# A change to a kernel

A Trainium2 kernel in raw Bass. Each change is traced through the code before it is run; then its result is given, and at the end why.

## The inputs

From the reference program:

~~~python
D_MODEL = 1024
BATCH = 1
SEQ = 256
DEPTH = 2
DEC_BATCH = 8
DEC_SEQ = 4
PAST_LEN = 1024
PAGE_SIZE = 128
HEAD_DIM = 64
ROT_DIM = HEAD_DIM // 4
ROPE_THETA = 500000.0
NORM_EPS = 1e-6
SCALE = HEAD_DIM ** -0.5
NEG_INF = -1e30
TINY = 1e-30
FORCE = 1e9
DIL_PATTERNS = ((128, 1), (512, 4), (2048, 16))
N_DIL = len(DIL_PATTERNS)
A_HEADS = 8
A_KV = 2
A_REP = A_HEADS // A_KV
A_WIDTH = A_HEADS * HEAD_DIM
A_QBLOCK = 128
B_WIDTH = D_MODEL // 2
CONV_W = 3
C_HEADS = 8
C_KV = 2
C_REP = C_HEADS // C_KV
C_WIDTH = C_HEADS * HEAD_DIM
CMP_LEN = 32
CMP_STRIDE = 16
CMP_HIDDEN = 2 * HEAD_DIM
SLC_BLOCK = 64
SLC_TOP = 16
WIN_C = 512
BAND = 128
C_QBLOCK = 64
N_NSA_ROWS = 4
N_BRANCH = 3
IN_NAMES = tuple(n for n, _ in IN_SPLITS)
IN_OFFSETS = tuple(int(v) for v in np.cumsum([w for _, w in IN_SPLITS])[:-1])
N_IN = sum(w for _, w in IN_SPLITS)
kernel_name = 'hybrid_dilated_conv_nsa_decoder_step'
~~~

The reference program's inputs, by name, type and shape:

~~~text
x_prompt: float32 [1, 256, 1024]
x_sample: float32 [8, 4, 1024]
cache_dil1_kv: float32 [2, 8, 128, 2, 2, 64]
cache_dil4_kv: float32 [2, 8, 512, 2, 2, 64]
cache_dil16_kv: float32 [2, 8, 1024, 2, 2, 64]
cache_win_kv: float32 [2, 8, 512, 2, 2, 64]
state_conv: float32 [2, 8, 2, 512]
cache_nsa_kv: float32 [2, 80, 128, 4, 2, 64]
page_table: int32 [8, 8]
norm_g: float32 [2, 1024]
w_in: float32 [2, 1024, 9752]
conv_w: float32 [2, 3, 512]
cmp_pe_k: float32 [2, 32, 64]
cmp_pe_v: float32 [2, 32, 64]
cmp_wk1: float32 [2, 2048, 128]
cmp_wk2: float32 [2, 128, 64]
cmp_wv1: float32 [2, 2048, 128]
cmp_wv2: float32 [2, 128, 64]
w_up_a: float32 [2, 512, 1024]
w_up_b: float32 [2, 512, 1024]
w_up_c: float32 [2, 512, 1024]
w_out: float32 [2, 1024, 1024]
final_norm_g: float32 [1024]
~~~

## The kernel

This version passes the check below. Parts that the changes do not touch are left out, as marked.

~~~python
import concourse.bass as bass
from concourse import mybir
import collections
import itertools
import numpy as np
FP32 = mybir.dt.float32
BF16 = mybir.dt.bfloat16
I32 = mybir.dt.int32
R32 = mybir.dt.float32r
ALU = mybir.AluOpType
ACT = mybir.ActivationFunctionType
AX = mybir.AxisListType
P = 128
D_MODEL = 1024
KT = D_MODEL // P
DEPTH = 2
SEQ = 256
REQ = 8
NEW = 4
NS = REQ * NEW
T = SEQ + NS
# ... lines 22 to 28 stand in the diff
HD = 64
HALF_ROT = 8
THETA = 500000.0
KV = 2
REP = 4
HEADS = KV * REP
# ... lines 35 to 43 left out
NCS = (PAST - CMP_LEN) // CMP_STRIDE + 1
NBLK = PAST // SLC
NPH = (REQ * PAGES * 5) // 4
D1, D4, D16, WIN = 128, 512, 1024, 512
K16 = D16 // 16 * NEW
HB = 2
RB = REQ // HB
PARTS = (P, P, NS)
TOK0 = (0, P, 2 * P)
G_TOK = 7
KEYED = ("d1", "d4", "d16", "win", "slc")
NK = len(KEYED)
VW = NK * P
VCOL = {n: P * i for i, n in enumerate(KEYED)}
A_TYPES = ("d1", "d4", "d16")
STEP = 4
CLASS = SEQ // STEP
# ... lines 61 to 63 left out
TILES = [("k", t) for t in KEYED] + [("cmp", 0), ("cmp", 1)] + [("q", t, r) for t in range(4) for r in range(REP)] + \
        [("v", t) for t in KEYED]
V_SLC = TILES.index(("v", "slc"))
V_FIRST, K_SLC = TILES.index(("v", "d1")), TILES.index(("k", "slc"))
# ... lines 68 to 82 left out
    at, out = 0, {}
# ... lines 84 to 88 left out
    layer = 0
def of_layer(key, layer):
    return (Now.layer if layer is None else layer, key)
class Signal:
    def __init__(self, nc, name, keys, by=1):
        self.sem, self.by, self.name = nc.alloc_semaphore(name), by, name
        self.place = {k: i + 1 for i, k in enumerate(keys)}
        assert len(self.place) == len(keys), name
        self.raised = 0
    def inc(self, key, layer=None):
        self.raised += 1
        assert self.place[of_layer(key, layer)] == self.raised, (self.name, key)
        return self.sem, self.by
    def at(self, key, layer=None):
        return self.sem, self.by * self.place[of_layer(key, layer)]
class Ring:
    def __init__(self, nc, name, keys, n, by=1, parts=lambda key: 1, free=True, first=0, given=(), restart=False,
# ... lines 106 to 108 left out
        self.full = [nc.alloc_semaphore(f"{name}{b}_full") for b in range(n)]
        self.free = [nc.alloc_semaphore(f"{name}{b}_free") for b in range(n)] if free else None
        self.released = set()
        self.slot, self.nth, self.fills, self.last = {}, {}, {}, {}
# ... lines 113 to 121 left out
    def buf(self, key, layer=None):
        return self.slot[of_layer(key, layer)]
    def fill(self, key, layer=None):
        return self.full[self.buf(key, layer)], self.by
    def is_full(self, key, layer=None):
        return self.full[self.buf(key, layer)], self.by * self.fills[of_layer(key, layer)]
    def release(self, key):
        k = of_layer(key, None)
        assert k not in self.released, k
        self.released.add(k)
        return self.free[self.slot[k]], 1
    def is_free(self, key):
        return self.free[self.buf(key)], self.nth[of_layer(key, None)] - 1
    def is_used(self, key, layer=None):
        return self.free[self.buf(key, layer)], self.nth[of_layer(key, layer)]
    def before(self, key):
        return self.last[of_layer(key, None)]
def wait(eng, sem_value):
    if sem_value[1] > 0:
        eng.wait_ge(*sem_value)
def by_class(z):
    lead = " ".join("pqr"[0:len(z.shape) - 1])
    return z.rearrange(f"{lead} (m c) -> {lead} c m", c=STEP)
# ... lines 145 to 159 left out
def steps(layer):
# ... lines 161 to 167 left out
    for i in range(len(TILES)):
# ... lines 169 to 171 left out
        if i == 0 and layer:
            out += [of_tile("split", 2), of_tile("round", 3), of_tile("split", 3), ("root",), ("rots",)]
        elif 0 < i < 4:
            out += tile_splits(*({2: (6,), 3: (7,)}, {1: (4, 5), 2: (6,), 3: (7,)})[layer].get(i, ()))
        elif i:
            if (layer, i) == (0, 4):
# ... lines 178 to 184 stand in the diff
                out.append((kind, NORM_AT[z]))
        if i in ROPE_AT:
            out.append(("rope",) + ROPE_AT[i])
        if i == TILES.index(("cmp", 1)):
            out.append(("pairs",))
    units, feats = prompt_units(), list(FEATS)
    out += [("vturn", 1), ("vturn", 2), ("gc",), ("score", units[0]), ("vturn", 3), ("vturn", 0)]
# ... lines 192 to 195 left out
    def ahead(kind):
        return [(kind, ("feat", n // 4), n % 4) for n in itertools.islice(coming[kind], 1)]
    pieces = [(hb, kind, bp, lh) for hb in range(HB) for kind in range(2) for bp in range(2) for lh in range(2)]
# ... lines 199 to 205 stand in the diff
        if i:
            out.append(("score", u))
        out += {14: [("pv", units[12])], 15: [("pv", units[13])]}.get(i, [])
# ... lines 209 to 211 left out
        out += [("exp", u)] + next_feat() + second("round") + late + [("scale", u)] + second("split") + [("gct",)] * (i == 0)
# ... lines 213 to 282 left out
    for layer in range(DEPTH):
# ... lines 284 to 291 left out
def trunk_program(nc, a, o):
    ALL = program_steps()
    STEPS = [s for layer, s in ALL if layer == 0]
    LAYERS = range(DEPTH)
# ... lines 296 to 312 left out
    ident = sb("ident", [P, P])
# ... lines 314 to 336 left out
    v_prompt = kvp[:, 0:2 * VW].rearrange("p (t n) -> p t n", t=2)
    v_new, v_stack = kvp[0:NS, 3968:3968 + VW], kvp[0:3 * NS, 3968:3968 + P]
# ... lines 339 to 346 left out
    g_hid, g_hidp, g_hidt = [old[:, 2820 + 64 * i:2820 + 64 * i + 2 * KV * NCP] for i in range(3)]
    w_gc = sb("w_gc", [P, KT, 32])
    gct = sb("gct", [P, 3, 24])
# ... lines 350 to 360 stand in the diff
    qTC = sb("qTC", [P, REP, SEQ])
    kT = sb("kT", [P, NK, SEQ])
    ktf = kT[:, :, :].rearrange("p t n -> p (t n)")
    kcr, kct = ktf[:, 0:256], ktf[:, 256:512]
    kTn = sb("kTn", [P, NK, NS])
# ... lines 366 to 381 left out
    rnB, total = short[:, KT * T:(KT + 1) * T], short[:, (KT + 1) * T:(KT + 1) * T + 3 * P]
# ... lines 383 to 401 left out
    ysb = old[:, 1874:1874 + n_ext]
    ustate = sb("ustate", [P, WT, 2 + REQ * 2])
# ... lines 404 to 409 stand in the diff
    w2 = sb("w2", [P, 2, HD])
    pe_c = sb("pe_c", [P, 2, 16])
    pe_b = sb("pe_b", [P, 2])
    kcz = sb("kcz", [P, KV, 32])
    PTc = [sb(f"PTc{hb}", [P, P]) for hb in range(HB)]
    small = sb("small", [P, 256])
    def col(at, n=1):
        return small[:, at:at + n]
    rn, eps = col(0, 3), col(3)
    rn_class, rn_tile = col(44, STEP), col(48, 2)
# ... lines 420 to 430 left out
    least, which, hitv, dropv = col(173), col(174), col(176, 16), col(192, 16)
    sgt = sb("sgt", [P, HB, 3, HEADS])
    ps = [nc.alloc_psum_tensor(f"bank{i}", [P, 512], FP32) for i in range(8)]
# ... lines 434 to 437 left out
    for layer, s in ALL:
# ... lines 439 to 441 left out
        elif k in ("proj", "gc", "feat", "gkc", "kc", "vc", "gate", "up", "down", "imp", "impsum") and not in_turn_bank(s):
# ... lines 443 to 463 left out
    PJ = Ring(nc, "proj_bank", pj_keys, 2)
    TR = Ring(nc, "turn_bank", tr_keys, 2)
# ... lines 466 to 468 left out
    pj = lambda k: ps[PJ.buf(k)]
    tr = lambda k: ps[2 + TR.buf(k)]
# ... lines 471 to 487 left out
    for hb in range(HB):
# ... lines 489 to 501 left out
    def bigb(k, big=big):
        if k in up_keys:
            return big[2][:, 2048 * UW.buf(k):2048 * (UW.buf(k) + 1)]
        return big[ring_of(k).buf(k)][:, :]
# ... lines 506 to 523 left out
    def split_part(z, k, q):
        n = z.shape[1] // 4
        return z[:, n * q:n * (q + 1)]
# ... lines 527 to 534 left out
    page_keys = sum([both("cmp", which, hb) for hb in range(HB) for which in range(2)], []) + both("slc", 0, 0) + \
        both("slc", 0, 1) + both("slc", 1, 0) + both("slc", 1, 1)
    PAGE_PLACES = [paged[0], paged[1], big[0]]
    PAGE_SLOTS = {("cmp", 0, 0): 1, ("cmp", 1, 0): 0, ("cmp", 0, 1): 1, ("cmp", 1, 1): 0, ("slc", 0, 0): 2,
# ... lines 539 to 546 stand in the diff
    def page_parts(piece):
        hb, kind, bp, lh = piece
        low = piece_rows(paged_r[PAGE_SLOTS[("cmp", kind, hb)]], piece)
        high = page_high[PIECES.index(piece) % 2].rearrange("p (m n) -> p m n", m=16)
        return [z.rearrange("p m (l n) -> p m l n", l=4) for z in (high, low)]
    def piece_rows(z, piece):
        _, _, bp, lh = piece
        rows = z[:, 2048 * bp:2048 * (bp + 1)].rearrange("p (m n) -> p m n", m=16)
# ... lines 555 to 561 left out
    sig = lambda name, keys, by=1: Signal(nc, name, layered(keys), by)
# ... lines 563 to 568 left out
    inverted = Signal(nc, "norm_factor_ready", all_of("root"))
# ... lines 570 to 605 left out
    dchain = nc.alloc_semaphore("dve_link")
    stored, stored_new = nc.alloc_semaphore("prompt_stored"), nc.alloc_semaphore("new_stored")
    copied = nc.alloc_semaphore("caches_copied")
    x_in = [nc.alloc_semaphore(f"x{i}_in") for i in range(KT // 2)]
    first_rounded, first_split = (Signal(nc, "first_rows_" + z, all_of("first")) for z in ("rounded", "split"))
    FIRST_ROWS = ((0, 1), (1, 2), (2, 3), (3, 4), (4, 6), (6, 8))
    first_in = [nc.alloc_semaphore(f"first_rows{i}_in") for i in range(len(FIRST_ROWS))]
# ... lines 613 to 622 stand in the diff
    tanhs = [s for s in STEPS if s[0] == "gate" or (s[0] == "feat" and s[1][0] == "z")]
    tanh_slot = {s: i % 4 for i, s in enumerate(tanhs)}
    def tanh_free(s):
# ... lines 626 to 628 left out
        before = tanhs[i - 4]
# ... lines 630 to 647 left out
        before = PTR.before(key)
        return pt_used(*before) if before else (None, 0)
    def big_used(layer, key):
        kind = key[0]
# ... lines 652 to 664 left out
        kind, which, hb, h = key
# ... lines 666 to 678 left out
    SMASKED = {"d4": [(0, 0, D4, "sd4", 0, "A", 0)], "mix": [(S_MIX, 0, MIX, "smix%d", 0, "A", 1)],
               "win": [(S_WIN, 0, WIN, "swin", 0, "win", 0)], "cmp": [(S_CMP, 0, NCS, "smisc%d", 2 * NS, "cmp", 0)],
               "new": [(S_WNEW, 0, NS, "smisc%d", 0, "win", 1), (S_SNEW, NS, NS, "smisc%d", NS, "slc", 2)]}
    def conv_window(y):
        return y[:, SEQ + 2:SEQ + 2 + 6 * REQ].rearrange("p (b t) -> p b t", t=6)
    CONSTS = [(rot_c[:, :], a["rot_c"]), (rot_s[:, :], a["rot_s"]), (ident[:, :], a["ident"])]
    LATE = [(page_no[:, :], a["page_table"]), (identb[:, :], a["identb"]), (masks[:, :], a["masks"]),
            (blk_c[:, :], a["blk_c"]), (blk_s[:, :], a["blk_s"]), (overlap[:, :], a["overlap"]), (group_sum[:, :], a["group_sum"]),
            (same_q[:, :], a["same_q"]), (pick[:, :, :], a["pick"]), (row_head[:, :], a["row_head"]),
# ... lines 688 to 696 stand in the diff
            queue.wait_ge(*big_used(Now.layer, split_keys[which - 2]))
        elif key[0:3] == ("slc", 0, 0):
            queue.wait_ge(*big_used(Now.layer, ("kA", 1)))
        elif key[0:3] == ("slc", 1, 0):
# ... lines 701 to 703 left out
        for i in page_share(key, z):
            b, g = divmod(i, PAGES)
            src = a["pool"][Now.layer, bass.ds(numbers[hb][i], 1), :, which + 2 * (kind == "slc"), :]
            queue.dma_start(request_pages(key, b)[:, g, :], src.rearrange("a p n -> (a p) n")).then_inc(*PG[z].fill(key))
    with nc.Block() as block:
        @block.sync
        def _(sp):
            Now.layer = 0
            def load_x(i):
                sp.dma_start(x[:, 2 * i:2 * i + 2, :], a["x"][:, 2 * i:2 * i + 2, :]).then_inc(x_in[i], 16)
            def load_first(i):
                cols = slice(512 * FIRST_ROWS[i][0], 512 * FIRST_ROWS[i][1])
                sp.dma_start(bigb(("tok", 0))[:, cols], a["w_first"][:, cols]).then_inc(first_in[i], 16)
# ... lines 717 to 730 left out
            for dst, src in CONSTS:
                sp.dma_start(dst, src).then_inc(const_in, 16)
            for layer in LAYERS:
# ... lines 734 to 739 stand in the diff
                    src = old[layer, b, NEW:n, :].rearrange("n c -> (n c)").rearrange("(s e) -> s e", s=16)
                    dst = new[layer, b, 0:n - NEW, :].rearrange("n c -> (n c)").rearrange("(s e) -> s e", s=16)
                    sp.dma_start(dst, src).then_inc(copied, 16)
                for key in loads:
                    if (layer, key) == (0, ("feat", 0)):
                        numbers = page_numbers(sp, 1)
                    at_key = {("vA", 0): both("cmp", 0, 0), ("kA", 1): both("cmp", 1, 0), ("vA", 1): both("cmp", 0, 1),
                              ("win", 1): both("cmp", 1, 1),
                              ("gate", 0, 0): both("slc", 0, 0) + both("slc", 0, 1) + [("slc", 1, 0, 0)],
                              ("up", 0, 0): [("slc", 1, 0, 1)] + both("slc", 1, 1)}
# ... lines 750 to 757 stand in the diff
                        sp.wait_ge(*pages_used(layer, ("slc", 1, 0, 1)))
                        sp.dma_start(x[:, :, :], a["x"] if layer == 0 else x_kept).then_inc(x_back, 16)
                    for user in place_used_by(layer, key):
                        sp.wait_ge(*big_used(*user))
# ... lines 762 to 772 left out
                    if kind == "tok":
                        dst, src = buf[:, :], a["w_tok"][layer, key[1]]
                    elif kind == "feat":
                        dst, src = buf[:, :], a["w_feat"][layer, key[1]]
                    elif kind == "kA":
                        dst, src = buf[:, 0:RB * 896], a["k_a"][layer, key[1]]
                    elif kind == "vA":
                        dst, src = buf[:, 0:RB * 896], a["v_a"][layer, key[1]]
                    elif kind == "win":
                        dst, src = buf[:, :], a["kv_win"][layer, key[1]]
                    elif kind == "gate":
                        dst, src = buf[:, :], a["w_gate"][layer, key[1], key[2]]
                    elif kind == "up":
                        dst, src = buf, a["w_up"][layer, key[1], key[2]]
# ... lines 787 to 793 stand in the diff
                        while layer_loads:
                            sp.dma_start(*layer_loads.pop(0)).then_inc(layer_in.sem, 16)
                    if key == ("feat", 5):
                        sp.wait_ge(*SC.is_full(("score", ("A", 1, REP - 1), KV - 1)))
                        sp.dma_start(long[:, :], a["w1"][layer]).then_inc(*w1_in.inc("all"))
# ... lines 799 to 804 left out
            for i in range(KT // 2):
                sp.wait_ge(y_ready, i + 1)
                sp.dma_start(o["y"][:, 2 * i:2 * i + 2, :], xnT[:, 2 * i:2 * i + 2, :]).then_inc(y_out, 16)
            sp.wait_ge(copied, 16 * DEPTH * len(copies))
            sp.wait_ge(y_out, 16 * (KT // 2))
        @block.gpsimd
        def _(pool):
            pool.wait_ge(*BIG.is_full(("tok", 2), 0))
            for dst, src in LATE:
                pool.dma_start(dst, src).then_inc(late_in, 16)
            numbers = page_numbers(pool, 0)
            def store(dst, src, done=stored_new):
                pool.dma_start(dst, src).then_inc(done, 16)
                return 1
            n_stores, n_new = 0, 0
            for layer, s in ALL:
                Now.layer = layer
                k = s[0]
                if (layer, s) == (1, ("root",)):
                    pool.wait_ge(*PJ.is_used(("down", 1, 3), 0))
                    pool.dma_start(x_kept, x[:, :, :]).then_inc(x_stored, 16)
                elif s == ("rope", "k", 0, 1):
# ... lines 827 to 832 stand in the diff
                elif s == ("vturn", 0):
# ... lines 834 to 840 stand in the diff
                    nk = P * (u[1] + 1)
                    pool.wait_ge(*weighed.at(u))
                    for z in range(2):
# ... lines 844 to 847 left out
                elif k == "pages":
                    if s[1] == 1:
                        pool.wait_ge(*u_state.at("all"))
# ... lines 851 to 855 left out
            pool.wait_ge(stored_new, 16 * n_new)
        @block.tensor
        def _(pe):
            mm = nc.tensor.matmul
# ... lines 860 to 871 left out
            def transposes(key, parts):
                wait(pe, TR.is_free(key))
                for i, (out, in_) in enumerate(parts):
                    n = in_.shape[0]
                    last = nc.tensor.transpose(out, in_, ident[0:n, 0:n])
                last.then_inc(*TR.fill(key))
# ... lines 878 to 880 left out
            for layer, s in ALL:
                Now.layer = layer
                k = s[0]
                if k == "root":
                    pe.wait_ge(set_up, 7)
                    wait(pe, TR.is_free(s))
                    if layer < DEPTH:
                        pe.wait_ge(*summed.at(("square", KT - 1)))
                        mm(tr(s)[:, 0:T], ones[:, :], total[:, 0:T], start=True, stop=True).then_inc(*TR.fill(s))
                        continue
                    pe.wait_ge(*summed.at(("square", KT - 2)))
                    for n, part in enumerate((total, squared_x[(KT - 1) % 2])):
                        if n:
                            pe.wait_ge(*squared.at(("square", KT - 1)))
                        for tt in range(3):
                            last = mm(tr(s)[:, tt:tt + 1], part[:, P * tt:P * (tt + 1)], ones[:, 0:1],
                                      start=(n == 0 and tt == 0), stop=(n == 1), skip_group_check=True)
                    last.then_inc(*TR.fill(s))
# ... lines 899 to 912 stand in the diff
                    for tt, n in enumerate(PARTS):
                        last = mm(tr(s)[:, P * tt:P * tt + n], rn[:, tt:tt + 1].to_broadcast([P, P]), ident[:, 0:n],
                                  start=True, stop=True, skip_group_check=True)
# ... lines 916 to 931 left out
                elif k == "proj":
# ... lines 933 to 935 left out
                    wait(pe, PJ.is_free(s))
# ... lines 937 to 940 left out
                elif k == "gc":
                    wait(pe, PJ.is_free(s))
                    pe.wait_ge(*gc_scaled.at("all"))
# ... lines 944 to 948 left out
                elif k == "gct":
# ... lines 950 to 952 left out
                    wait(pe, TR.is_free(s))
                    for tt in range(3):
                        last = mm(tr(s)[:, 32 * tt:32 * tt + 24], gcT_padded[:, P * tt:P * (tt + 1)],
                                  group_sum[:, :], start=True, stop=True, skip_group_check=True)
                    last.then_inc(*TR.fill(s))
                elif k == "vturn":
                    j = s[1]
# ... lines 960 to 975 stand in the diff
                    wait(pe, PJ.is_free(s))
                    if i == 0:
# ... lines 978 to 980 left out
                    precise(pj(s)[:, 0:T], lambda c: (wh[:, c, :], wl[:, c, :]),
                            lambda c: (xnT_high[:, c, :], xnT_low[:, c, :]), KT, item, q4).then_inc(*PJ.fill(s))
                elif k == "score":
# ... lines 984 to 988 left out
                    for g in range(KV):
                        wait(pe, SC.is_free(s + (g,)))
                    head_rows = [slice(HD * g, HD * (g + 1)) for g in range(KV)]
                    if br == "A":
                        for t in range(3):
                            for h in range(2):
                                mine = slice(P * qt + CLASS * h, P * qt + CLASS * (h + 1))
# ... lines 996 to 1017 left out
                elif k == "pvs":
# ... lines 1019 to 1021 left out
                    wait(pe, O.is_free(okey))
                    heads = ob(okey)[:, :].rearrange("p (r n) -> p r n", r=REP)
                    for i, (t, kb) in enumerate(unit_chunks(last_unit)):
                        for h in range(2 if t == "d4 and d16" else 1):
                            for g in range(KV):
                                rows = slice(HD * g, HD * (g + 1))
                                if t == "d4 and d16":
                                    mine = slice(CLASS * h, CLASS * (h + 1))
# ... lines 1030 to 1032 left out
                                else:
                                    vals = VCOL[t] + HD * g
                                    last = mm(heads[rows, :, :], v_prompt[:, kb, vals:vals + HD],
                                              four_heads[:, KV * i + g, :, :], start=(i == 0), stop=False,
                                              skip_group_check=True)
                    last.then_inc(*(O.fill(okey) if br == "A" else pv_done.inc(s)))
                elif k == "pv":
# ... lines 1040 to 1043 left out
                    if r == 0:
                        wait(pe, O.is_free(okey))
# ... lines 1046 to 1052 left out
                elif k == "ghid":
                    pe.wait_ge(*w1_in.at("all"))
                    pe.wait_ge(*paired.at("all"))
                    wait(pe, PJ.is_free(s))
# ... lines 1057 to 1076 left out
                elif k == "gates":
                    pe.wait_ge(*TR.is_used(("gct",)))
                    wait(pe, PJ.is_free(s))
                    for hb in range(HB):
                        last = mm(pj(s)[:, 32 * hb:32 * hb + 24], pick[:, hb, :], gct[:, 2, :], start=True, stop=True,
                                  skip_group_check=True)
                    last.then_inc(*PJ.fill(s))
                elif k == "cscore":
# ... lines 1085 to 1088 left out
                    mm(sc(s)[:, 0:256], identb[:, :], masks[:, m0:m1], start=True, stop=False,
                       skip_group_check=True)
# ... lines 1091 to 1146 left out
                elif k == "sscore":
                    _, hb, what = s
                    wait(pe, SC.is_free(s))
# ... lines 1150 to 1152 left out
                    elif what == "win":
                        pe.wait_ge(*BIG.is_full(("win", hb)))
# ... lines 1155 to 1179 left out
                    else:
                        z = int(what[-1])
                        for pg in PG:
                            for h in range(2):
                                pe.wait_ge(*pg.is_full(("slc", 0, hb, h)))
# ... lines 1185 to 1192 left out
                elif k == "imp":
                    hb = s[1]
                    pe.wait_ge(*TR.is_used(("cmpt", hb)))
                    wait(pe, PJ.is_free(s))
                    mm(pj(s)[:, 0:NBLK + 1], PTc[hb][:, :], overlap[:, :], start=True, stop=True)\
                        .then_inc(*PJ.fill(s))
                elif k == "impsum":
                    hb = s[1]
                    pe.wait_ge(*PJ.is_used(("imp", hb)))
                    wait(pe, ring_for(s).is_free(s))
                    mm(bank_for(s)[:, 0:NBLK + 1], same_q[:, :], impt, start=True, stop=True).then_inc(*ring_for(s).fill(s))
# ... lines 1204 to 1213 left out
                elif k == "spv":
                    _, hb, what = s
                    okey, pkey = ("o", "s", hb), ("sturn", hb, what)
                    if what == "d4":
                        wait(pe, O.is_free(okey))
                    pe.wait_ge(*pt_full(pkey))
                    pt, out = ptb(pkey), ob(okey)
                    if what in ("d4", "mix"):
                        pe.wait_ge(*BIG.is_full(("vA", hb)))
                        vals = bigb(("vA", hb))[:, 0:RB * 896].rearrange("p (b c n) -> p b c n", b=RB, c=7)
                        n, c0 = (4, 0) if what == "d4" else (3, 4)
                        for c in range(n):
                            for b in range(RB):
                                last = mm(out[32 * b:32 * (b + 1), 0:P], pt[:, P * c + 32 * b:P * c + 32 * (b + 1)],
# ... lines 1228 to 1234 stand in the diff
                        for c in range(4):
                            for b in range(RB):
                                last = mm(out[32 * b:32 * (b + 1), P:2 * P], pt[:, P * c + 32 * b:P * c + 32 * (b + 1)],
                                          vals[:, b, 4 + c, :], start=False, stop=False, skip_group_check=True)
                    elif what == "cnew":
                        pe.wait_ge(*PJ.is_used(("vc", hb)))
                        mm(out[:, P:2 * P], pt[:, 0:P], v_padded[:, 0:P], start=False, stop=True, skip_group_check=True)
                        mm(out[:, 2 * P:3 * P], pt[:, P:2 * P], v_padded[:, P:2 * P], start=False, stop=False,
                           skip_group_check=True)
                        for b in range(RB):
                            rows = slice(64 * (b % 2), 64 * (b % 2) + NCS)
                            last = mm(out[32 * b:32 * (b + 1), 3 * P:4 * P], PTc[hb][rows, 32 * b:32 * (b + 1)],
                                      vcs[hb][rows, P * (b // 2):P * (b // 2 + 1)], start=False, stop=True,
                                      skip_group_check=True)
                    else:
                        z = int(what[-1])
                        for pg in PG:
                            for h in range(2):
                                pe.wait_ge(*pg.is_full(("slc", 1, hb, h)))
# ... lines 1254 to 1264 left out
                elif k == "gate":
                    _, fh, i, q4 = s
                    wait(pe, PJ.is_free(s))
# ... lines 1268 to 1271 left out
                elif k == "up":
                    _, fh, i, q4 = s
                    pe.wait_ge(*o_split.at(i))
                    wait(pe, PJ.is_free(s))
# ... lines 1276 to 1279 left out
                elif k == "down":
                    _, nh, q4 = s
                    wait(pe, PJ.is_free(s))
# ... lines 1283 to 1287 left out
        def _(act):
# ... lines 1289 to 1291 left out
            for layer, s in ALL:
                Now.layer = layer
                k = s[0]
                if k == "start":
# ... lines 1296 to 1304 left out
                    f(xg_high[:, i, :] if layer < DEPTH else xg[:, i, :], x[:, i, :], ACT.Identity,
                      scale=gT[:, layer, i:i + 1]).then_inc(*x_rounded.inc(s))
# ... lines 1307 to 1313 left out
                elif k == "root":
                    act.wait_ge(*TR.is_full(s))
                    dst, src = (rnB, tr(s)[:, 0:T]) if layer < DEPTH else (rn, tr(s)[:, 0:3])
# ... lines 1317 to 1328 stand in the diff
                elif k == "proj" and TILES[s[1]][0] != "cmp":
                    i = s[1]
                    act.wait_ge(*proj_ring(layer, s).is_full(s))
                    kind = TILES[i][0]
# ... lines 1333 to 1344 stand in the diff
                elif k == "vturn":
                    act.wait_ge(*TR.is_full(s))
# ... lines 1347 to 1355 stand in the diff
                            factors = [rn_tile[:, j - 1:j], rn_class[:, 2 * j - 2:2 * j - 1], rn_class[:, 2 * j - 1:2 * j],
                                       rn[:, j - 1:j]]
                            for i, factor in enumerate(factors):
# ... lines 1359 to 1377 stand in the diff
                        act.wait_ge(*big_used(*high_used_by(layer, item)))
                    if item == ("gate", 0, 0):
# ... lines 1380 to 1383 left out
                    elif item == ("gate", 0, 2):
                        act.wait_ge(*pages_used(layer, ("slc", 1, 1, 1)))
                    elif item == ("up", 0, 0):
                        act.wait_ge(*(PJ.is_full(("gate", 0, 0, 1)) if q < 2 else pv_done.at(("spv", 1, "cnew"))))
                        if q == 2:
                            act.wait_ge(stored_new, 16 * NEW_STORES * (layer + 1))
# ... lines 1390 to 1393 left out
                elif k == "first":
                    c = s[1]
                    act.wait_ge(first_in[[first <= c < end for first, end in FIRST_ROWS].index(True)], 16)
                    f(first_high[:, c, :, :], first_raw[:, c, :, :], ACT.Copy).then_inc(*first_rounded.inc(s))
                elif k == "gc":
                    act.wait_ge(*PJ.is_full(s))
                    f(gcT, pj(s)[:, 0:T], ACT.Copy).then_inc(*PJ.release(s))
                elif k == "gct":
# ... lines 1402 to 1404 left out
                    last.then_inc(*TR.release(s))
                elif k == "feat":
                    kind, kt = s[1:]
                    if kind == "h":
# ... lines 1409 to 1411 left out
                        f(hsb[:, :], pj(s)[:, 0:T], ACT.Copy).then_inc(*PJ.release(s))
# ... lines 1413 to 1433 left out
                elif k == "pturn":
                    u = s[1]
                    wait(act, pt_place_free(u))
                    if u == UNITS[0] and layer:
                        act.wait_ge(x_stored, 16)
                    for j in turns_in(s[1]):
# ... lines 1440 to 1442 left out
                        f(pt_place(u, j), tr(key)[:, 0:cols].rearrange("p (b n) -> p b n", n=P), ACT.Copy)\
                            .then_inc(*TR.release(key))
                elif k == "ghid":
                    act.wait_ge(*PJ.is_full(s))
                    f(g_rows, pj(s)[:, 0:P], ACT.Copy).then_inc(*PJ.release(s))
                elif k == "ghidt":
                    act.wait_ge(*TR.is_used(s))
                    f(g_hidt, g_hidp, ACT.Tanh, scale=0.5).then_inc(*hid_tanh.inc(s))
                elif k == "wround":
                    kind, part = s[1:]
                    if kind == 0:
                        act.wait_ge(*PJ.is_full(("ghid",)))
# ... lines 1455 to 1479 left out
                elif k in ("gkc", "kc"):
# ... lines 1481 to 1483 left out
                    if k == "gkc":
                        act.wait_ge(*zeroed.at("all"))
                        blocks = vcz.rearrange("p (g j d) -> p g j d", g=KV, j=REP)
# ... lines 1487 to 1532 left out
        def _(dve):
# ... lines 1534 to 1564 left out
            for layer, s in ALL:
# ... lines 1566 to 1636 left out
                elif k == "rope":
# ... lines 1638 to 1646 left out
                    if kind == "k":
                        types = slice(4 * t + part.start, 4 * t + part.stop)
                        dilated = len([i for i in range(types.start, types.stop) if KEYED[i] in A_TYPES])
                        if dilated:
                            dst = kT[:, types.start:types.start + dilated, :].rearrange("p q (c m) -> p q c m", c=STEP)
# ... lines 1652 to 1657 left out
                    else:
# ... lines 1659 to 1663 left out
                        for kv in range(KV):
                            rows = slice(HD * kv, HD * (kv + 1))
# ... lines 1666 to 1759 left out
                elif k == "scale":
# ... lines 1761 to 1770 left out
                    else:
# ... lines 1772 to 1775 left out
                        gates = gct[:, qt, 8:24].rearrange("p (z g r) -> p z g r", z=2, g=KV)[:, :, :, r]
# ... lines 1777 to 2021 left out
    key = rb * 1000 + rg * 100 + rt
    c["same_q"] = (key[:, None] == key[None, :]).astype(f)
    pick = np.zeros((P, HB, P), f)
    for hb in range(HB):
# ... lines 2026 to 2051 left out
    for hb in range(HB):
        mine = jn // NEW == RB * hb + rb[:, None]
# ... lines 2054 to 2057 left out
    at, total = mask_at()
# ... lines 2059 to 2078 left out
    at, cols = 0, {}
# ... lines 2080 to 2182 left out
~~~

## The check

Each version is built for the chip and then run in the instruction-level simulator with its race detector on. The run must end, and the outputs must be finite and agree with the reference within bounds. A version can fail by a data race, a semaphore race, a deadlock, NaN or inf, wrong values, a read of memory that it has not written, or a refusal by the build. The simulator fills memory that was never written with NaN and refuses most reads of bytes that still belong to an earlier tile.

## Change 1, to the kernel above

~~~diff
--- before.py
+++ after.py
@@ -22,7 +22,7 @@
 PROMPT_STORES = 3
 POOL_PAGES = 15
 POOL_PAGES_FIRST = 8
-NEW_STORES = 3
+NEW_STORES = 6
 PAST = 1024
 PAGE = 128
 PAGES = PAST // PAGE
@@ -178,7 +178,7 @@
                 out += [("root",), ("rots",)]
             last_low = [("nlow", KT - 1)] if NORM_AT.get(i - 2) == KT - 1 else []
             out += last_low + tile_splits(*[n for n in (i + 4,) if n < len(TILES) + SPLIT_AHEAD])
-        if i == (2 if layer else 8):
+        if i == (14 if layer else 26):
             out.append(("rnt",))
         for kind, z in (("nround", i - 1), ("nlow", i - 2), ("norm", i)):
             if z in NORM_AT and (kind, NORM_AT[z]) not in out:
@@ -199,7 +199,7 @@
     begun = iter(pieces)
     begin = lambda: [(kind,) + z for z in itertools.islice(begun, 1) for kind in ("pround", "psplit")]
     w1_split = lambda kind, part: [("wround", kind, part), ("wsplit", kind, part)]
-    blocks = {(1, 1): [("gates",)], (4, 1): [("vstack",)], (10, 0): [("ghid",)],
+    blocks = {(1, 1): [("gates",)], (10, 0): [("ghid",)],
               (11, 0): [("ghidt",)], (12, 0): [("gkc",)], (13, 0): [("cscore", 0)], (14, 0): [("cturn", 0)],
               (14, 1): [("cpv", 0), ("gateC", 0)], (15, 0): [("cscore", 1)] + begin(), (15, 1): begin()}
     for i, u in enumerate(units):
@@ -350,11 +350,11 @@
     oT = [sb(f"oT_{m}", [P, WT, T]) for m in "abc"]
     raw_q = [oT[0], oT[2], oT[1], oT[0]]
     raw_v = oT[2]
-    v_near, v_win = raw_v[:, 0, :], raw_v[:, 3, :]
-    v_far = raw_v[:, 1:3, :].rearrange("p t n -> p (t n)")
-    far_blocks = v_far[:, 0:2 * SEQ].rearrange("p (c t m) -> p t c m", c=STEP, t=2)
-    def new_tokens(i):
-        return v_far[:, 2 * SEQ + NS * (i - 1):2 * SEQ + NS * i] if i in (1, 2) else raw_v[:, i, SEQ:T]
+    v_flat = raw_v[:, :, :].rearrange("p t n -> p (t n)")
+    v_near, v_far = v_flat[:, 0:SEQ], v_flat[:, SEQ:3 * SEQ]
+    v_fresh, v_win = v_flat[:, 3 * SEQ:3 * SEQ + 4 * NS], v_flat[:, 3 * SEQ + 4 * NS:4 * T]
+    near_blocks = v_near.rearrange("p (c m) -> p c m", c=STEP)
+    far_blocks = v_far.rearrange("p (c t m) -> p t c m", c=STEP, t=2)
     qTA = long[:, 0:3 * REP * SEQ].rearrange("p (t r n) -> p t r n", t=3, r=REP)
     w1 = long[:, :].rearrange("p (k l n) -> p k l n", k=2, l=16)
     mT = long[:, 0:KT * T].rearrange("p (k n) -> p k n", k=KT)
@@ -404,6 +404,7 @@
     ustart = sb("ustart", [P, WT, REQ, 2])
     conv_w = sb("conv_w", [P, WT, 3])
     tanh = sb("tanh", [P, 4, T])
+    rn_rows = tanh[0:1, :, :].rearrange("p i n -> p (i n)")[:, 0:5 * P]
     prod = sb("prod", [P, T])
     page_high = [qTC_high[:, :], rounded("tanh", [P, 4 * T], "_pages")[:, 0:1024]]
     raw_k = [oT[1][:, 0:4, :], prod[:, :].unsqueeze(1)]
@@ -539,8 +540,11 @@
                   ("slc", 0, 1): 1, ("slc", 1, 0): 3, ("slc", 1, 1): 0}
     HALF = RB * PAGES // 2
     def page_share(key, z):
+        mine = range(HALF * key[3], HALF * (key[3] + 1))
+        if key[0:3] == ("slc", 1, 1):
+            return [i for i in mine if (i % 4 != 3) == (z == 0)]
         n = POOL_PAGES_FIRST if key[0:3] == ("cmp", 0, 0) else POOL_PAGES
-        return [i for i in range(HALF * key[3], HALF * (key[3] + 1)) if (i % 2 == 0 and i < 2 * n) == (z == 0)]
+        return [i for i in mine if (i % 2 == 0 and i < 2 * n) == (z == 0)]
     PG = [Ring(nc, f"pages_{who}", layered(page_keys), 8, by=16, parts=lambda key, z=z: len(page_share(key, z)),
                free=False, slots=lambda key: 2 * PAGE_SLOTS[key[0:3]] + key[3])
           for z, who in enumerate(("pool", "sp"))]
@@ -613,10 +617,10 @@
     second_in = [nc.alloc_semaphore(f"second_weights{q}_in") for q in range(4)]
     by_row = lambda z: z.rearrange("p (c q n) -> p c q n", c=KT, q=4)
     first_raw, first_high, first_low = by_row(bigb(("tok", 0))), by_row(high(("tok", 0))), by_row(low(("tok", 0)))
+    by_row_ready = sig("norm_factor_by_row", ["all"])
     g_in, const_in, late_in = [nc.alloc_semaphore(n) for n in ("norm_g_in", "constants_in", "late_constants_in")]
-    v_stacked = Signal(nc, "new_values_stacked", [(z, "all") for z in LAYERS])
     FIRST = gate_keys[0]
-    first_half_in = [nc.alloc_semaphore(f"half_{i}_of_first_gate_in") for i in range(2)]
+    first_gate_in = [nc.alloc_semaphore(f"quarter_{i}_of_first_gate_in") for i in range(4)]
     x_kept = nc.dram_tensor("x_kept", [P, KT, T], FP32).ap()
     x_stored, x_back = nc.alloc_semaphore("x_stored"), nc.alloc_semaphore("x_back")
     set_up, ones_ready, y_ready, y_out = [nc.alloc_semaphore(n) for n in ("set_up", "ones_ready", "y_ready", "y_out")]
@@ -688,9 +692,9 @@
             (row_kv[:, :], a["row_kv"]), (row_some[:, :], a["row_some"]), (n_pads[:, :], a["n_pads"]), (number[:, :], a["number"])]
     def page_numbers(queue, z):
         queue.wait_ge(late_in, 16 * len(LATE))
+        mine = [sorted({i for key in page_keys if key[2] == hb for i in page_share(key, z)}) for hb in range(HB)]
         return [{i: queue.value_load(page_no[0:1, hb * RB * PAGES + i:hb * RB * PAGES + i + 1], min_val=0,
-                                     max_val=NPH - 1) for h in range(2) for i in page_share(("cmp", 1 - z, hb, h), z)}
-                for hb in range(HB)]
+                                     max_val=NPH - 1) for i in mine[hb]} for hb in range(HB)]
     def load_pages(queue, key, z, numbers):
         kind, which, hb, h = key
         if kind == "cmp" and hb == 0:
@@ -734,6 +738,9 @@
                 Now.layer = layer
                 n_copies, layer_loads = 0, []
                 copies = [(n, b) for n in ("dil1", "dil4", "dil16", "win") for b in range(REQ)]
+                def load_first_gate(q):
+                    sp.dma_start(split_part(bigb(FIRST), FIRST, q), split_part(a["w_gate"][layer, 0, 0], FIRST, q))\
+                        .then_inc(first_gate_in[q], 16)
                 def copy_cache(name, b):
                     old, new = a["cache_" + name], o["kept_" + name]
                     n = old.shape[2]
@@ -750,8 +757,8 @@
                     for page_key in at_key.get(key, []):
                         load_pages(sp, page_key, 1, numbers)
                         if page_key == ("slc", 1, 0, 1):
-                            sp.dma_start(bigb(FIRST)[:, 2048:4096], a["w_gate"][layer, 0, 0][:, 2048:4096])\
-                                .then_inc(first_half_in[1], 16)
+                            load_first_gate(2)
+                            load_first_gate(3)
                     if key == ("gate", 0, 0):
                         sp.wait_ge(*pages_used(layer, ("slc", 0, 0, 1)))
                     elif key == ("gate", 1, 0):
@@ -787,7 +794,8 @@
                     else:
                         dst, src = buf[:, :], a["w_out"][layer, key[1]]
                     if key == FIRST:
-                        sp.dma_start(dst[:, 0:2048], src[:, 0:2048]).then_inc(first_half_in[0], 16)
+                        load_first_gate(0)
+                        load_first_gate(1)
                     else:
                         sp.dma_start(dst, src).then_inc(*ring_of(key).fill(key))
                     if kind == "tok":
@@ -827,6 +835,14 @@
                     pool.wait_ge(*roped.at(("k", 0, 1)))
                     n_stores += store(o["keys_prompt"][layer], kT[:, :, :], stored)
                     n_new += store(o["keys_new"][layer], kTn[:, :, :])
+                elif k == "rnt":
+                    pool.wait_ge(*inverted.at(("root",)))
+                    fresh = rnB[0:1, SEQ:T].unsqueeze(1).to_broadcast([1, P // NS, NS])
+                    nc.gpsimd.tensor_copy(rn_rows[:, 0:P].rearrange("p (j t) -> p j t", t=NS), fresh)
+                    for c in range(STEP):
+                        one = by_class(rnB[0:1, 0:SEQ])[:, c, :].unsqueeze(1).to_broadcast([1, 2, CLASS])
+                        last = nc.gpsimd.tensor_copy(rn_rows[:, P * (c + 1):P * (c + 2)].rearrange("p (h m) -> p h m", h=2), one)
+                    last.then_inc(*by_row_ready.inc("all"))
                 elif k == "pairs":
                     pool.wait_ge(*PJ.is_used(("proj", TILES.index(("cmp", 1)))))
                     n_stores += store(o["raw_rows"][layer], raw_cmp, stored)
@@ -834,7 +850,9 @@
                     for j in (3, 0):
                         pool.wait_ge(*TR.is_used(("vturn", j)))
                     n_stores += store(o["values_prompt"][layer], v_prompt, stored)
-                    n_new += store(o["values_new"][layer], v_new)
+                    for i in range(len(A_TYPES)):
+                        n_new += store(o["values_new"][layer][:, P * i:P * (i + 1)], v_stack[NS * i:NS * (i + 1), :])
+                    n_new += store(o["values_new"][layer][:, VCOL["win"]:VW], v_new[:, VCOL["win"]:VW])
                 elif k == "scale" and s[1][0] == "C":
                     u = s[1]
                     slot = UNITS.index(u) % 2
@@ -899,14 +917,9 @@
                 elif k == "rnt":
                     pe.wait_ge(*inverted.at(("root",)))
                     pe.wait_ge(const_in, 16 * len(CONSTS))
-                    ordered = by_class(rnB[0:1, 0:SEQ])
-                    wait(pe, TR.is_free(s))
-                    for c in range(STEP):
-                        for h in range(2):
-                            mm(tr(s)[CLASS * h:CLASS * (h + 1), 3 + c:4 + c], ordered[:, c, :], ident[0:1, 0:1],
-                               start=True, stop=True, skip_group_check=True)
-                    transposes(s, [(tr(s)[0:PARTS[tt], tt:tt + 1], rnB[0:1, TOK0[tt]:TOK0[tt] + PARTS[tt]])
-                                   for tt in range(3)])
+                    pe.wait_ge(*by_row_ready.at("all"))
+                    rows = [rnB[0:1, 0:P], rnB[0:1, P:SEQ]] + [rn_rows[:, P * i:P * (i + 1)] for i in range(STEP + 1)]
+                    transposes(s, [(tr(s)[:, i:i + 1], z) for i, z in enumerate(rows)])
                 elif k == "spread":
                     pe.wait_ge(*inverted.at(("root",)))
                     wait(pe, TR.is_free(s))
@@ -960,16 +973,13 @@
                     for i in [V_SLC] if j == 0 else range(V_FIRST + 2, V_FIRST + 4):
                         pe.wait_ge(*PJ.is_used(("proj", i)))
                     if j == 0:
-                        transposes(s, [(tr(s)[0:PARTS[tt], P * tt:P * (tt + 1)],
-                                        prod[:, TOK0[tt]:TOK0[tt] + PARTS[tt]]) for tt in range(3)])
+                        transposes(s, [(tr(s)[:, P * tt:P * (tt + 1)], prod[:, t0:t0 + P])
+                                       for tt, t0 in enumerate((0, P, T - P))])
                     else:
-                        if j < 3:
-                            mine, c = slice(P * (j - 1), P * j), 2 * (j - 1)
-                            sources = [v_near[:, mine], v_far[:, P * c:P * (c + 1)], v_far[:, P * (c + 1):P * (c + 2)],
-                                       v_win[:, mine]]
-                        else:
-                            sources = [new_tokens(i) for i in range(4)]
-                        transposes(s, [(tr(s)[0:PARTS[j - 1], P * i:P * (i + 1)], z) for i, z in enumerate(sources)])
+                        mine, c = slice(P * (j - 1), P * j), 2 * (j - 1)
+                        sources = [v_fresh] if j == 3 else \
+                            [v_near[:, mine], v_far[:, P * c:P * (c + 1)], v_far[:, P * (c + 1):P * (c + 2)], v_win[:, mine]]
+                        transposes(s, [(tr(s)[:, P * i:P * (i + 1)], z) for i, z in enumerate(sources)])
                 elif k == "feat":
                     i = FEATS.index(s[1:])
                     item = ("feat", i // 4)
@@ -1228,7 +1238,7 @@
                                           vals[:, b, c0 + c, :], start=(what == "d4" and c == 0), stop=False,
                                           skip_group_check=True)
                     elif what == "anew":
-                        pe.wait_ge(*v_stacked.at("all"))
+                        pe.wait_ge(*TR.is_used(("vturn", 3)))
                         last = mm(out[:, 0:P], pt[0:3 * NS, 0:P], v_stack, start=False, stop=True, skip_group_check=True)
                     elif what == "win":
                         vals = bigb(("win", hb))[:, :].rearrange("p (b c n) -> p b c n", b=RB, c=8)
@@ -1317,12 +1327,12 @@
                     f(dst, src, ACT.Sqrt, bias=eps, scale=1.0 / D_MODEL).then_inc(*TR.release(s))
                 elif k == "rnt":
                     act.wait_ge(*TR.is_full(s))
-                    f(rn[:, 0:2], tr(s)[:, 0:2], ACT.Copy)
+                    f(rn, tr(s)[:, 0:3], ACT.Copy)
                     f(rn_class, tr(s)[:, 3:3 + STEP], ACT.Copy)
                     for h in range(2):
                         rows = slice(CLASS * h, CLASS * (h + 1))
-                        f(rn_tile[rows, :], tr(s)[rows, 3 + h:3 + STEP:2], ACT.Copy)
-                    f(rn[0:NS, 2:3], tr(s)[0:NS, 2:3], ACT.Copy).then_inc(*TR.release(s))
+                        last = f(rn_tile[rows, :], tr(s)[rows, 3 + h:3 + STEP:2], ACT.Copy)
+                    last.then_inc(*TR.release(s))
                 elif k == "nround":
                     act.wait_ge(*normed.at(("norm", s[1])))
                     f(xnT_high[:, s[1], :], xnT[:, s[1], :], ACT.Copy).then_inc(*norm_rounded.inc(s))
@@ -1333,12 +1343,14 @@
                     if TILES[i] in RAW_AFTER:
                         act.wait_ge(*roped.at(RAW_AFTER[TILES[i]]))
                     dst = raw_q[TILES[i][1]][:, TILES[i][2], :] if kind == "q" else raw_k[i // K_SLC][:, i % K_SLC, :] \
-                        if kind == "k" else prod[:, :] if i == V_SLC else raw_v[:, i - V_FIRST, :]
-                    if kind == "v" and TILES[i][1] in A_TYPES:
+                        if kind == "k" else prod[:, :]
+                    if kind == "v" and i != V_SLC:
                         t = i - V_FIRST
-                        classes = far_blocks[:, t - 1, :, :] if t else v_near[:, 0:SEQ].rearrange("p (c m) -> p c m", c=STEP)
-                        f(classes, by_class(pj(s)[:, 0:SEQ]), ACT.Copy)
-                        f(new_tokens(t), pj(s)[:, SEQ:T], ACT.Copy).then_inc(*PJ.release(s))
+                        if TILES[i][1] in A_TYPES:
+                            f(far_blocks[:, t - 1, :, :] if t else near_blocks, by_class(pj(s)[:, 0:SEQ]), ACT.Copy)
+                        else:
+                            f(v_win, pj(s)[:, 0:SEQ], ACT.Copy)
+                        f(v_fresh[:, NS * t:NS * (t + 1)], pj(s)[:, SEQ:T], ACT.Copy).then_inc(*PJ.release(s))
                         continue
                     f(dst, proj_bank(s)[:, 0:T], ACT.Copy, scale=SCALE if kind == "q" else 1.0)\
                         .then_inc(*proj_ring(layer, s).release(s))
@@ -1347,9 +1359,10 @@
                     j = s[1]
                     if j == 0:
                         slc = slice(VCOL["slc"], VCOL["slc"] + P)
-                        for tt, n in enumerate(PARTS):
-                            last = f(v_prompt[:, tt, slc] if tt < 2 else v_new[:, slc], tr(s)[0:n, P * tt:P * (tt + 1)],
-                                     ACT.Identity, scale=rn[0:n, tt:tt + 1])
+                        for tt in range(3):
+                            rows = slice(P - NS, P) if tt == 2 else slice(0, P)
+                            last = f(v_prompt[:, tt, slc] if tt < 2 else v_new[:, slc], tr(s)[rows, P * tt:P * (tt + 1)],
+                                     ACT.Identity, scale=rn[rows, tt:tt + 1])
                         last.then_inc(*TR.release(s))
                     else:
                         if j < 3:
@@ -1359,19 +1372,16 @@
                                 last = f(v_prompt[:, j - 1, P * i:P * (i + 1)], tr(s)[:, P * i:P * (i + 1)], ACT.Identity,
                                          scale=factor)
                         else:
-                            last = f(v_new[:, 0:512], tr(s)[0:NS, :], ACT.Identity, scale=rn[0:NS, 2:3])
+                            f(v_stack, tr(s)[0:3 * NS, 0:P], ACT.Identity, scale=rn[0:3 * NS, 2:3])
+                            last = f(v_new[:, VCOL["win"]:VCOL["win"] + P], tr(s)[3 * NS:P, 0:P], ACT.Identity,
+                                     scale=rn[3 * NS:P, 2:3])
                         last.then_inc(*TR.release(s))
-                elif k == "vstack":
-                    act.wait_ge(*TR.is_used(("vturn", 3)))
-                    for t in range(1, 3):
-                        last = f(v_stack[NS * t:NS * (t + 1), :], v_new[:, P * t:P * (t + 1)], ACT.Copy)
-                    last.then_inc(*v_stacked.inc("all"))
                 elif k == "round":
                     item, q = s[1:]
                     if (layer, item) == (0, ("tok", 1)):
                         act.wait_ge(second_in[q], 16)
                     elif item == FIRST:
-                        act.wait_ge(first_half_in[q // 2], 16 * (layer + 1))
+                        act.wait_ge(first_gate_in[q], 16 * (layer + 1))
                     else:
                         act.wait_ge(*ring_of(item).is_full(item))
                     if high_used_by(layer, item):
~~~

### Trace

1. The diff, in order.
 - `NEW_STORES` 3 to 6: the count behind ACT's wait on `stored_new`.
 - `rnt` moves from tile 8 to 26 in layer 0, and from 2 to 14 in layer 1.
 - The `vstack` step is dropped.
 - `raw_v` (`oT[2]`) is cut into `v_near`, `v_far`, `v_fresh`, `v_win`.
 - `rn_rows` is a view of `tanh` partition 0, 640 columns.
 - `page_share` gives `("slc",1,1,h)` a new split; `page_numbers` follows.
 - `by_row_ready` is new, `v_stacked` goes, `first_half_in` x2 becomes `first_gate_in` x4.
 - SP loads the first gate in quarters.
 - Pool gets an `rnt` branch of five copies and stores new values in four DMAs.
 - PE's `rnt`, `vturn` and `anew` change.
 - ACT's `rnt`, v `proj`, `vturn` and `round` change.

2. Store count. Does 6 match the issued DMAs? The old 3 included one `keys_new` and one `values_new` store, so one more lies in omitted lines. `values_new` now issues three for `A_TYPES` plus one for `VCOL["win"]:VW`, which is four. 1 + 4 + 1 = 6. ACT waits for 96 in layer 0 and 192 in layer 1, each the full sum so far, so no partial DMA completion can meet it. Pool's last wait uses `n_new`, which counts itself. Columns: 0:128, 128:256, 256:384 from the three 32-row groups of `v_stack`, then 384:640 from `v_new`. All 640 are covered.

3. Layout of `raw_v`. With four rows of T = 288 the flat width is 1152. `v_near` is 0:256, `v_far` 256:768, `v_fresh` 768:896, `v_win` 896:1152. They are disjoint and exact. `near_blocks` is [P,4,64], matching `by_class(pj(s)[:, 0:SEQ])`. `far_blocks` is (c=4, t=2, m=64) = 512. Tile t writes `v_fresh[:, 32t:32t+32]` for t = 0..3. For the first, middle and last tile these are 0:32, 32:64, 96:128, so all 128 columns are written before `vturn 3`.

4. Could the v d1 write now touch q data not yet roped? `raw_q[1]` is `oT[2]`, and d1 now also writes flat 768:800, which is in row 2. ACT waits `roped.at(RAW_AFTER[TILES[i]])`; the map is left out. The q type 1 tiles are 11..14 and v d1 is tile 23. The old d4 tile already wrote rows 1 and 2. Whether d1's own entry covers all of q type 1 is not printed; no printed line shows a gap.

5. `vturn` on PE. For j = 1, 2 the sources have the same columns as before: `v_near[:, mine]`, two class blocks, `v_win[:, mine]`. For j = 3 one transpose of `v_fresh` gives rows 0:32 d1, 32:64 d4, 64:96 d16, 96:128 win. The wait loop over tiles `V_FIRST + 2` and `V_FIRST + 3` covers both projection banks, and ACT releases tiles in order, so d1 and d4 are covered too. For j = 0, T-P = 160, so tokens 160..287 land in rows 0..127 and new tokens 256..287 in rows 96..127. The old 32-row part becomes `rows = slice(P - NS, P)` = 96:128. Values agree.

6. `vturn` on ACT. `f(v_stack, tr(s)[0:3*NS, 0:P], scale=rn[0:3*NS, 2:3])` starts at partition 0 throughout. The win copy reads PSUM partitions 96:128, its scale also starts at 96, and it writes partitions 0:32. Is that shift legal? The removed `vstack` copied partitions 0:32 into 32:64 on this engine, and 96 is a quadrant start. One start address per operand, with partitions taken from dim 0, is how the Trainium skill's SBUF page describes operands, so separate starts are expressible.

7. Factors. `rn[:, 2]` must hold the new-token factor repeated four times. Pool copies `rnB[0:1, SEQ:T]` broadcast to [1,4,32] into `rn_rows[:, 0:128]`, so row 32j+t gets token t. PE transposes seven rows into columns 0..6: two prompt tiles, fresh, four classes. Class row c is [1,2,64] copies of class c, hence column 3+c has class c in both halves, as the old `mm` pairs gave. `rn_tile` reads columns 3,5 for h=0 and 4,6 for h=1. `rn` copies 0:3 on all 128 partitions, all written. The last `rn_rows` slice is 512:640, inside 1152.

8. Ordering of `rn_rows`. Pool waits `inverted.at(("root",))`, writes, and increments on the fifth copy. The five outputs are disjoint and all on partition 0, one Q7 core, and no copy reads another's output, so the skill's GPSIMD warning about cross-core reads does not bite. The GpSimd queue is strict FIFO by the Trainium skill's PSUM page. PE waits `by_row_ready.at("all")`, and `transposes` does `wait(pe, TR.is_free(key))` itself. `sig` layers the key: 1 in layer 0, 2 in layer 1.

9. Does `tanh` hold live data then? It serves gate and z features, and as `page_high[1]`. In layer 1 the root factor depends on x after `down` of layer 0, whose inputs come after the tanh products; the page matmuls come earlier still. The next writers on ACT (z tanh, `pround`) follow ACT's own `act.wait_ge(*TR.is_full(s))` for `rnt`, which follows PE's reads. In layer 0 nothing printed uses `tanh` before tile 26. This closes on the printed lines.

10. Is `rn` needed between the old and new places? `rots`, `norm` and `rope` go with `rnB`; the printed `rn`, `rn_class` and `rn_tile` readers are the `vturn` steps, after all tiles. In layer 0 `pairs` (tile 6) already ran before the old place at 8, so it needs none. Can Pool's new branch deadlock? Before it stand the k rope (tile <= 14 in layer 1) and `pairs`, each fed by earlier steps. The `pages` positions are left out.

11. `v_stack` consumers. `anew` now waits `TR.is_used(("vturn", 3))`; ACT releases on the second copy, after `v_stack`'s, on a FIFO engine. `v_new` columns 128:384 of partitions 0:32 are no longer written. The store no longer reads them. `v_padded` is two 128-column groups used for the win and slc values; its filler is left out, but d4/d16 columns have no place in it. Reuse of `kvp` in layer 1 follows the 96 wait.

12. Page split. HALF = 16. For `("slc",1,1,0)` Pool takes i with i%4 != 3, twelve, and SP takes 3,7,11,15. Disjoint and complete, and `parts` calls the same function, so PE's `is_full` counts follow. `page_numbers` unions every key: Pool has 15 for hb 0 and 24 for hb 1 = 39 registers, against 30 before; SP needs 24 + 17 = 41 as before. 39 stays below what a queue already loads, though Pool's own limit is not stated. Every index used has an entry.

13. First gate. `split_part` takes width//4 = 1024 columns. Quarters 0,1 load at `key == FIRST`, 2,3 after `("slc",1,0,1)`, matching the old halves 0:2048 and 2048:4096. ACT waits `first_gate_in[q]` at 16*(layer+1), with one DMA per layer per semaphore. The helper is defined inside the layer loop before use.

14. Weighing. No fault follows from the printed lines. The riskiest new access is Pool's write into `tanh` partition 0, closed by `pool.wait_ge(*inverted.at(("root",)))` before and ACT's wait on `TR.is_full` after. Leftover risks, a race on `oT[2]` through an unseen `RAW_AFTER` entry and Pool's register count, are possible only. The forecast is a pass.

Verdict before the run: it passes the check (chance of passing: 83 in 100).

### Result

The version failed with a data race.

~~~text
RaceCondition: Single-core race (core 0)
READ(small_124) without proper synchronization with prior op WRITE(small_124) which is Activation instruction #94, but this READ is only synchronized with Activation instructions through #90.
Prior Instruction I-12586 : ACT Activation out=[dt.float32@small_124_set+48:[[256, 64], [1, 2]]] in=[dt.float32@bank3_set+3:[[512, 64], [2, 2]], 0, 1, 0] func=ActivationFunctionType.Copy 
Current Instruction I-12592 : ACT Activation wait:S[turn_bank0_full]>=2 out=[dt.float32@kvp_79_set:[[4608, 128], [1, 128]]] in=[dt.float32@bank2_set:[[512, 128], [1, 128]], 0, dt.float32@small_124_set+48:[[256, 128], [1, 1]], 0] func=ActivationFunctionType.Identity 
~~~

## Trying a fix

The prior instruction, #94, is ACT's `rn_tile` write for `h` = 0 in `rnt`: columns from 48, read from `bank3` at 3. The current one is `vturn` 1's Identity out of `bank2`, which takes column 48 as its scale. Its wait, `turn_bank0_full` >= 2, follows PE's transposes. PE waits there for tiles 25 and 26, and `TR.is_free` looks at slot 0, while `rnt` fills slot 1. Coverage through #90 is likely tile 26's release. At step 8 `rnt` preceded those releases; the move to 26 puts it behind them. ACT queue order alone does not make its write visible. `vturn` 1 needs `rnt`'s release, which sits on the last copy. A wait on ACT beside the first reader covers `rn`, `rn_class` and the later `vturn` steps too.

~~~diff
--- before.py
+++ after.py
@@ -1358,4 +1358,6 @@
                     act.wait_ge(*TR.is_full(s))
                     j = s[1]
+                    if j == 1:
+                        act.wait_ge(*TR.is_used(("rnt",)))
                     if j == 0:
                         slc = slice(VCOL["slc"], VCOL["slc"] + P)
~~~

The release counted by `TR.is_used(("rnt",))` comes from ACT's fourth `rnt` copy, issued earlier on the same queue, so the wait cannot deadlock and covers all four writes. The slot's next release, for `vturn` 2, is issued after the wait, so no semaphore race arises. `ghidt` already waits on a turn release this way. What remains is a fault hidden behind this one, in layer 1 or in the new page split; a pass is likelier. Chance of passing: 80 in 100.

The patched version passed the check.

The run confirms that a wait in `vturn` 1 for `rnt`'s release closes the race; it passed the simulator's check and was not run on a chip. The patch cures the fault and keeps the whole change. In layer 1, where `rnt` comes at tile 14, the awaited tile releases already order the read, so the wait adds nothing needed there. That tile 26's release is #90 remains a guess at left-out lines, marked as likely.

## Why change 1 failed

The deciding rule, from the message, is that ACT's program order alone does not order its read after its write. Before the change, `rnt` preceded the releases of tiles 25 and 26 that PE awaits, so the existing chain covered the factors.

The VectorE page measures a stale ScalarE accumulator output used as the next op's `scale`, and says that on DVE one intervening op removes such staleness. Between the reported write and the read at least the `h` = 1 copy intervenes, but the read takes the rows that this copy writes too, so harm on a chip is unclear (not run).

The trace in hindsight. Step 10 went wrong. It asked whether `rn` is "needed between the old and new places" and stopped at "the printed `rn`, `rn_class` and `rn_tile` readers are the `vturn` steps, after all tiles". Being later on ACT was taken as being ordered. The quoted sentence also misses a printed reader of `rn`, PE's `spread`; that one seems to read what `root` writes into `rn` after the last layer, so it decides nothing here. Step 7 checked only the values of `rn_tile`. Step 14 then ranked `tanh` as the riskiest access.

The printed code was enough to raise the doubt, though the line that places each `proj` step relative to `rnt` is left out. `TILES` gives the numbers of the two tiles that PE's `vturn` 1 awaits, and the new place of `rnt` in layer 0 is the later of them.

Step 6 also checked only partition starts for `scale=rn[...]`, not ordering. In the patched version the wait at `vturn` 1 covers that read too. The recounts in steps 2, 3 and 12 hold.

To carry over. When a change moves a write later, or its reader earlier, on one engine, follow the waits that come before the reader, through other engines too, and check that one of them needs an increment raised after that write has completed, or that an explicit drain of that engine stands between the two. On ACT or DVE the engine's program order alone does not count, and a release of the other turn bank counts only if it is raised after the write.
